# A change to a kernel

A Trainium2 kernel in Tile. Each change is traced through the code before it is run; then its result is given, and at the end why.

## The inputs

From the reference program:

~~~python
D_MODEL = 1024
BATCH = 1
SEQ = 256
DEPTH = 2
CHUNK = 64
Q_BLOCK = 128
MLA_HEADS = 8
Q_LORA = 384
KV_LORA = 256
QK_NOPE = 64
QK_ROPE = 32
V_HEAD = 64
ROPE_THETA = 10000.0
MLSTM_HEADS = 8
MLSTM_HEAD_DIM = 64
MLSTM_W = MLSTM_HEADS * MLSTM_HEAD_DIM
MLSTM_CONV = 4
D_FF = 2816
FFN_CONV = 3
MLA_W = MLA_HEADS * V_HEAD
IN_SIZES = (Q_LORA, KV_LORA, QK_ROPE,
            MLSTM_W, MLSTM_W, MLSTM_W, MLSTM_W,
            MLSTM_HEADS, MLSTM_HEADS,
            D_MODEL, D_MODEL)
IN_COLS = sum(IN_SIZES)
kernel_name = "hybrid_mla_mlstm_convffn_adaln"
_drawn_inputs = setup_inputs
def setup_inputs(seed: int = 0) -> dict:
    key = jax.random.key(seed)
    ks = jax.random.split(key, 32)
    f32 = jnp.float32
    def nrm(k, shape, scale):
        return jax.random.normal(k, shape, f32) * scale
    def gain(k, shape):
        return 1.0 + 0.02 * jax.random.normal(k, shape, f32)
    offsets = jax.random.randint(ks[2], (BATCH, 1), 0, 4096, dtype=jnp.int32)
    positions = offsets + jnp.arange(SEQ, dtype=jnp.int32)[None, :]
    gate_b = jnp.concatenate([
        0.1 * jax.random.normal(ks[12], (DEPTH, MLSTM_HEADS), f32),
        3.0 + 3.0 * jax.random.uniform(ks[13], (DEPTH, MLSTM_HEADS), f32)], axis=-1)
    return {
        "x": nrm(ks[0], (BATCH, SEQ, D_MODEL), 1.0),
        "c": nrm(ks[1], (BATCH, D_MODEL), 1.0),
        "positions": positions,
        "ada_w": nrm(ks[3], (DEPTH, D_MODEL, 6 * D_MODEL), 0.5 * D_MODEL ** -0.5),
        "ada_b": nrm(ks[4], (DEPTH, 6 * D_MODEL), 0.02),
        "norm_mix_w": gain(ks[5], (DEPTH, D_MODEL)),
        "w_in": nrm(ks[6], (DEPTH, D_MODEL, IN_COLS), D_MODEL ** -0.5),
        "q_norm_w": gain(ks[7], (DEPTH, Q_LORA)),
        "kv_norm_w": gain(ks[8], (DEPTH, KV_LORA)),
        "w_uq": nrm(ks[9], (DEPTH, Q_LORA, MLA_HEADS * (QK_NOPE + QK_ROPE)), Q_LORA ** -0.5),
        "w_ukv": nrm(ks[10], (DEPTH, KV_LORA, MLA_HEADS * (QK_NOPE + V_HEAD)), KV_LORA ** -0.5),
        "mlstm_conv_w": nrm(ks[11], (DEPTH, MLSTM_CONV, 2 * MLSTM_W), MLSTM_CONV ** -0.5),
        "mlstm_conv_b": nrm(ks[14], (DEPTH, 2 * MLSTM_W), 0.02),
        "mlstm_gate_b": gate_b,
        "mlstm_head_norm_w": gain(ks[15], (DEPTH, MLSTM_W)),
        "w_br_mla": nrm(ks[16], (DEPTH, MLA_W, D_MODEL), MLA_W ** -0.5),
        "w_br_mlstm": nrm(ks[17], (DEPTH, MLSTM_W, D_MODEL), MLSTM_W ** -0.5),
        "w_out": nrm(ks[18], (DEPTH, D_MODEL, D_MODEL), D_MODEL ** -0.5),
        "norm_ffn_w": gain(ks[19], (DEPTH, D_MODEL)),
        "ffn_w_up": nrm(ks[20], (DEPTH, D_MODEL, 2 * D_FF), D_MODEL ** -0.5),
        "ffn_conv_w": nrm(ks[21], (DEPTH, FFN_CONV, 2 * D_FF), FFN_CONV ** -0.5),
        "ffn_conv_b": nrm(ks[22], (DEPTH, 2 * D_FF), 0.02),
        "ffn_w_down": nrm(ks[23], (DEPTH, D_FF, D_MODEL), D_FF ** -0.5),
        "final_norm_w": gain(ks[24], (D_MODEL,)),
    }
def setup_inputs(seed=0):
    import zlib
    import numpy as np
    out = dict(_drawn_inputs(seed))
    spreads = {}
    factors = {'norm_mix_w': 8.0,
     'q_norm_w': 8.0,
     'kv_norm_w': 8.0,
     'mlstm_conv_b': 64.0,
     'mlstm_head_norm_w': 8.0,
     'norm_ffn_w': 6.136,
     'ffn_conv_b': 6.438,
     'final_norm_w': 8.469}
    for name, (base, spread) in spreads.items():
        noise = np.random.default_rng([zlib.crc32(name.encode()), seed]).standard_normal(out[name].shape)
        drawn = base * np.exp(spread * noise) if base else spread * noise
        out[name] = __import__('jax').numpy.asarray(drawn.astype(out[name].dtype))
    for name, factor in factors.items():
        out[name] = (out[name] * factor).astype(out[name].dtype)
    return out
~~~

## The kernel

This version passes the check below. Parts that the changes do not touch are left out, as marked.

~~~python
import math
from contextlib import ExitStack
import numpy as np
import concourse.bacc as bacc
import concourse.bass as bass
import concourse.tile as tile
from concourse import mybir
from concourse.bass_utils import run_bass_kernel_spmd
F32 = mybir.dt.float32
F32R = mybir.dt.float32r
BF16 = mybir.dt.bfloat16
I32 = mybir.dt.int32
# ... lines 13 to 16 left out
P = 128
T = 256
D = 1024
KB = D // P
DEPTH = 2
NH = 8
# ... lines 23 to 26 left out
_OFF = {}
# ... lines 28 to 30 left out
    _OFF[_k] = _n
    _n += _w
NPP = _n
# ... lines 34 to 40 left out
C_MID = math.fmod(2.0 ** 4 / TWO_PI, 1.0)
D1 = _top_bits(C_MID, 11)
# ... lines 43 to 48 stand in the diff
        self.list, self.raws, self.parts = [], {}, {}
        self.loaded = self.at = 0
# ... lines 51 to 92 stand in the diff
        return self.parts.pop(n)
def hybrid_trunk(ctx, tc, a):
    nc = tc.nc
    pe, act, dve = nc.tensor, nc.scalar, nc.vector
    def pool(name, bufs, space=None):
        if space is None:
# ... lines 99 to 108 stand in the diff
    def nm(s):
        uid[0] += 1
        return f"{s}_{uid[0]}"
    def bank(tag, bufs):
        return psum.tile([P, 512], F32, name=nm(tag), tag=tag, bufs=bufs)
    def mm_bank():
        return bank("mm", 2)
    def aux_bank():
        return bank("aux", 3)
    def num_bank():
        return bank("num", 2)
    def y_bank():
        return bank("yb", 1)
    def w256(dt=F32, tag="w256", bufs=9):
        return work.tile([P, T], dt, name=nm(tag), tag=tag, bufs=bufs)
    def w384(tag="w384", bufs=6):
        return work.tile([P, 384], F32, name=nm(tag), tag=tag, bufs=bufs)
    def w512(tag="w512", bufs=4):
# ... lines 127 to 139 stand in the diff
                next(g)
            except StopIteration:
                sides.remove(g)
    def drain():
        while sides:
            advance()
    def unit(slots, evict=None, ada=()):
        for i, s in enumerate(slots):
            advance()
            W.emit_piece()
            if i in ada:
                pump()
            s()
        if evict is not None:
            spawn(evict)
    def fm_steps(out, w, h, ks, msl, h0=0, start=True, stop=True):
        wh, wl = w
        hh, hl = h
# ... lines 158 to 166 stand in the diff
        tsl = slice(tb * P, tb * P + P)
# ... lines 168 to 189 stand in the diff
                         start=k0 == 0, stop=k0 == 4)
            return run
        return [slot(j, k0) for j in range(2) for k0 in (0, 4)], outs
    mod = [const.tile([P, 48], F32, name=f"mod{l}") for l in range(DEPTH)]
    pp = const.tile([P, DEPTH, NPP], F32, name="pp")
    x = const.tile([P, KB, T], F32, name="x")
    sact = const.tile([P, D], F32, name="sact")
# ... lines 197 to 263 stand in the diff
            q = wt()
            dve.tensor_scalar(q[r_], pr[r_], M0, -M0, ALU.add, ALU.add)
            if first:
                dve.tensor_tensor(f[r_], pr[r_], q[r_], ALU.subtract)
# ... lines 268 to 278 stand in the diff
        dve.scalar_tensor_tensor(f[r_], f[r_], TWO_PI, low[r_], ALU.mult, ALU.add)
        k = wt()
        dve.tensor_scalar(k[r_], f[r_], 1.0 / TWO_PI, M0, ALU.mult, ALU.add)
        dve.tensor_scalar(k[r_], k[r_], -M0, None, ALU.add)
        dve.scalar_tensor_tensor(f[r_], k[r_], -PI_A, f[r_], ALU.mult, ALU.add)
# ... lines 284 to 292 left out
    def rsqrt_cols(v, n):
# ... lines 294 to 297 left out
        scale = 1.0
        for _ in range(3):
            t = small(n)
            y2 = small(n)
            if n <= 2:
                for j in range(n):
                    dve.tensor_scalar(t[:, j:j + 1], y[:, j:j + 1], y[:, j:j + 1], v[:, j:j + 1],
                                      ALU.mult, ALU.mult)
# ... lines 306 to 371 stand in the diff
        AA = mt([P, 2, 16], "AA")
        ealo = mt([P, 2, 8], "ealo")
# ... lines 374 to 396 stand in the diff
                sq = w256()
                act.activation(sq, src, AF.Square)
                dve.tensor_copy(cc_[:, i0 + i, :], src)
                sqs.append(sq)
# ... lines 401 to 407 left out
        def misc_evict(misc):
            act.activation(gt, misc[0:40], AF.Identity, bias=ppc(l, "gb", 0, 0, 40))
            r1 = w256()
            r2 = w256()
            dve.tensor_tensor(r1[64:96], misc[64:96], trig[64:96], ALU.mult)
            dve.tensor_tensor(r2[64:96], misc[96:128], trig[96:128], ALU.mult)
            kr = w256(tag="kr", bufs=1)
            dve.tensor_tensor(kr[64:96], r1[64:96], r2[64:96], ALU.add)
            for p0 in (64, 96):
                nc.gpsimd.dma_start(kall[p0:p0 + 32], kr[64:96].unsqueeze(1).to_broadcast([32, NH, T]))
            o_ = _OFF["hn"]
            dve.tensor_scalar(hnh, pp[:, l, o_:o_ + 4], 0.5, None, ALU.mult)
            yield
        def c_norms():
            v = small(4)
            for c, o, n in ((0, 0, 3), (2, 6, 2)):
# ... lines 424 to 444 stand in the diff
                pe.transpose(b1[:, tb * 40:tb * 40 + 40], gt[:, tb * P:(tb + 1) * P], ident[:40, :40])
# ... lines 446 to 448 left out
            def g8():
                return work.tile([P, 2, 8], F32, name=nm("g8"), tag="g8", bufs=10)
# ... lines 451 to 471 left out
            mg = 1.5 * 2.0 ** 15
# ... lines 473 to 479 stand in the diff
            pe.matmul(cs[:, 16:32], tri, LF[:, 1, :], start=False, stop=True)
            yield
            dve.tensor_copy(CS, cs[:, 0:32].rearrange("p (b g) -> p b g", b=2))
# ... lines 483 to 488 stand in the diff
                pe.transpose(at[0:8, tb * P:(tb + 1) * P], AA[:, tb, 0:8], ident)
            yield
# ... lines 491 to 496 stand in the diff
            for tb in range(2):
                pe.transpose(mt_[:, tb * 8:tb * 8 + 8], M[:, tb * P:(tb + 1) * P], ident[:8, :8])
# ... lines 499 to 503 left out
        def conv_silu(blk0, srcs):
# ... lines 505 to 619 left out
        def mlstm_out(i, nb):
# ... lines 621 to 628 left out
            den = small(8)
# ... lines 630 to 632 left out
            dve.reciprocal(den, den)
            ss = small(8)
            dve.tensor_reduce(ss, sqn, AX.X, ALU.add)
            v = small(8)
# ... lines 637 to 648 stand in the diff
                    pe.transpose(tr[:, b * T + tb * P:b * T + tb * P + P],
                                 hm[:, 4 * tb + 2 * b:4 * tb + 2 * b + 2, :], ident)
            yield
            yy = w512()[:, 0:512]
            dve.scalar_tensor_tensor(v2(yy), tho[:, 2 * i:2 * i + 2, :], 1.0, v2(tr), ALU.add, ALU.mult)
            yield
            for b in range(2):
                blk = 2 * i + b
                act.activation(ylh[:, blk, :], yy[:, b * T:(b + 1) * T], AF.Copy, scale=hnh[:, blk:blk + 1])
            yield
            for b in range(2):
# ... lines 660 to 704 stand in the diff
        def vm_slots(w, b):
            def slot(tb, k0):
                def run():
                    tm_steps(b[:, tb * T:(tb + 1) * T], w, h, range(k0, k0 + 4), tb, slice(0, 256),
                             start=k0 == 0, stop=k0 == 4)
                return run
            return [slot(tb, k0) for tb in range(2) for k0 in (0, 4)]
        def run_filler(i, ada=()):
            w = W.take()
            b = mm_bank()
            if i < 2:
                unit(vm_slots(w, b), vm_evict(i, b), ada)
                return
            def slot(j, k0):
                def run():
                    fm_steps(b[:, j * T:(j + 1) * T], w, h, range(k0, k0 + 4), slice(j * P, (j + 1) * P),
                             start=k0 == 0, stop=k0 == 4)
                return run
            unit([slot(j, k0) for j in range(2) for k0 in (0, 4)], gate_evict(i - 2, b), ada)
        run_filler(0, ada=(0, 2))
        yb = nb = None
        for hd in range(NH):
            if hd % 4 == 0:
# ... lines 728 to 735 stand in the diff
        ml = hpool.tile([P, KB, T], F32R, name=nm("ml"), tag="hl")
        def merge_a(m0, b):
            dst = tga[:, m0:m0 + 2, :]
# ... lines 739 to 747 left out
        for y, merge in (((yah, yal), merge_a), ((ylh, yll), merge_b)):
            for c in range(2):
                w = W.take()
                for q in range(2):
                    b = mm_bank()
                    def slot(j, b=b, w=w, q=q, y=y):
                        def run():
                            fm_steps(b[:, j * T:(j + 1) * T], w, y, range(4),
# ... lines 756 to 773 stand in the diff
            zs = []
            for s, src in enumerate(srcs):
                b = 2 * j + s
                z = w256(tag="z", bufs=4)
                act.activation(z, src, AF.Identity, bias=ppc(l, "fcb", b), scale=ppc(l, "fcw", 3 * b + 2))
# ... lines 779 to 789 left out
            t = w256()
            dve.tensor_tensor(t, g, zs[1], ALU.mult)
# ... lines 792 to 802 stand in the diff
            if s == 0:
                banks[m] = mm_bank()[:, :T]
            def slot(ks, out=banks[m], w=w, s=s):
                def run():
                    fm_steps(out, w, (gh, gl), ks, slice(0, P), h0=hb * s,
# ... lines 808 to 817 stand in the diff
            p, q = 2 * mp, 2 * mp + 1
            order += [(p, 0), (q, 0), (p, 1), (q, 1)] if mp < 3 else [(p, 0), (p, 1), (q, 0), (q, 1)]
        return order
    for l in range(DEPTH):
        for ci in range(7):
# ... lines 823 to 826 left out
        for ci in range(7, 19):
            W.add(a["w_in"][l, ci], KB, 256)
        for k in ("w_bra", "w_brl"):
            for c in range(2):
                W.add(a[k][l, c], 4, 512)
        for c in range(4):
            W.add(a["w_out"][l, c], KB, 256)
        for j in range(FB):
# ... lines 835 to 883 stand in the diff
    return np.moveaxis(v.reshape(v.shape[:-1] + (nb, P)), -1, -2)
def _pack(w, cols):
    K, M = w.shape
    w = w.reshape(K // P, P, M // cols, cols).transpose(2, 1, 0, 3)
    return np.ascontiguousarray(w.reshape(M // cols, P, (K // P) * cols))
# ... lines 889 to 894 left out
    cst = np.zeros((P, 2 * P), np.float32)
# ... lines 896 to 900 left out
    csts = np.zeros((P, 2), np.float32)
    csts[:, 0] = (10000.0 ** (-np.arange(16) / 16.0)).astype(np.float32)[i % 16]
    csts[:, 1] = np.where(i % 32 < 16, -1.0, 1.0)
    sel = np.zeros((40, NH), np.float32)
    for h in range(NH):
        sel[h, h] = 1.0
        sel[32 + h, h] = 1.0
    mrow = np.zeros((1, 2 * P), np.float32)
# ... lines 909 to 913 left out
    cq, ckv, kr, q, k, v, o, im, fm, ga, gl = [np.arange(off[j], off[j + 1]) for j in range(11)]
# ... lines 915 to 918 left out
    cols = []
# ... lines 920 to 928 left out
def _layout(i):
# ... lines 930 to 935 left out
    pp = np.zeros((P, DEPTH, NPP), np.float32)
# ... lines 937 to 940 left out
    for l in range(DEPTH):
# ... lines 942 to 955 left out
        put("fin", l, _blocks(i["final_norm_w"], 8))
# ... lines 957 to 964 stand in the diff
    out["w_ukv"] = per_layer(lambda l: _pack(i["w_ukv"][l][:, ukv_cols], 1024)[0])
    out["w_bra"] = per_layer(lambda l: _pack(i["w_br_mla"][l], 512))
    out["w_brl"] = per_layer(lambda l: _pack(i["w_br_mlstm"][l], 512))
    out["w_out"] = per_layer(lambda l: _pack(i["w_out"][l], 256))
# ... lines 969 to 985 left out
~~~

## The check

Each version is built for the chip and then run in the instruction-level simulator with its race detector on. The run must end, and the outputs must be finite and agree with the reference within bounds. A version can fail by a data race, a semaphore race, a deadlock, NaN or inf, wrong values, a read of memory that it has not written, or a refusal by the build. The simulator fills memory that was never written with NaN and refuses most reads of bytes that still belong to an earlier tile. Tile gives a tile its slot at its first write; tiles of one tag take their slots in the order in which the code first writes them, while other ready work may be reordered; a deadlock over slots is found when the kernel is built. The race detector takes semaphore waits and drains, with what follows from them, as order. Queue order serves between TensorE's matmuls and transposes, except in the row-tile case below; on another engine it does not order a compute instruction's write after an earlier compute instruction's read, whatever the distance. It also counts as data races, when nothing orders them, two engines on one PSUM bank and 32-partition quadrant, reads included; two matmuls from different row tiles of one tiling mode into one bank and quadrant; and two Pool instructions in which different Q7 cores both read or both write the same 16 partitions, the cores being counted from each operand's start partition. A wait on an engine's compute instruction covers its earlier compute instructions. Most reads of SBUF or PSUM bytes last written under another tensor's name are refused, padding included.

## Change 1, to the kernel above

~~~diff
--- before.py
+++ after.py
@@ -43,6 +43,16 @@
 D2 = C_MID - D1
 PI_A = 6.28125
 PI_B = TWO_PI - PI_A
+RSQ_SCALE = -2.0 * (-2.0 * (-2.0) ** 3) ** 3
+class _Part:
+    def __init__(self, nk, m):
+        self.nk, self.m, self.cut, self.tiles = nk, m, (nk + 1) // 2, []
+    def cols(self, i):
+        return (self.cut if i == 0 else self.nk - self.cut) * self.m
+    def at(self, k, sl):
+        i = int(k >= self.cut)
+        o = (k - i * self.cut) * self.m
+        return self.tiles[i][:, o + sl.start:o + sl.stop]
 class _Weights:
     def __init__(self, nc, raw, hi, lo, nm, ahead):
         self.nc, self.raw, self.hi, self.lo, self.nm, self.ahead = nc, raw, hi, lo, nm, ahead
@@ -51,42 +61,59 @@
         self.pieces = []
     def add(self, src, nk, m):
         self.list.append((src, nk, m))
-    def raw_tile(self, src, cols):
-        t = self.raw.tile([P, 2048], F32, name=self.nm("raw"), tag="raw")
-        self.nc.sync.dma_start(t[:, :cols], src)
-        return t
     def load_to(self, n):
         while self.loaded < min(n, len(self.list)):
             src, nk, m = self.list[self.loaded]
-            self.raws[self.loaded] = self.raw_tile(src, nk * m)
+            part = _Part(nk, m)
+            c0 = 0
+            for i in range(2):
+                c = part.cols(i)
+                t = self.raw.tile([P, 1024], F32, name=self.nm("raw"), tag="raw")
+                self.nc.sync.dma_start(t[:, :c], src[:, c0:c0 + c])
+                part.tiles.append(t)
+                c0 += c
+            self.raws[self.loaded] = part
             self.loaded += 1
-    def queue_split(self, n):
+    def queue_split(self, n, spare=None):
         if n >= len(self.list) or n in self.parts:
             return
         self.load_to(n + 1)
         src, nk, m = self.list[n]
         raw = self.raws.pop(n)
-        hi = self.hi.tile([P, 2048], F32R, name=self.nm("whi"), tag="whi")
-        lo = self.lo.tile([P, 2048], F32R, name=self.nm("wlo"), tag="wlo")
-        cols = nk * m
-        cut = (nk + 1) // 2 * m
-        def piece(c0, c1):
+        hi, lo = _Part(nk, m), _Part(nk, m)
+        def piece(i):
             def emit():
-                self.nc.scalar.copy(hi[:, c0:c1], raw[:, c0:c1])
-                self.nc.vector.tensor_tensor(lo[:, c0:c1], raw[:, c0:c1], hi[:, c0:c1].bitcast(F32),
-                                             ALU.subtract)
+                c = raw.cols(i)
+                r = raw.tiles[i][:, :c]
+                if spare:
+                    h = spare.tile([P, 1024], F32R, name=self.nm("shi"))
+                    l = spare.tile([P, 1024], F32R, name=self.nm("slo"))
+                else:
+                    h = self.hi.tile([P, 1024], F32R, name=self.nm("whi"), tag="whi")
+                    l = self.lo.tile([P, 1024], F32R, name=self.nm("wlo"), tag="wlo")
+                self.nc.scalar.copy(h[:, :c], r)
+                self.nc.vector.tensor_tensor(l[:, :c], r, h[:, :c].bitcast(F32), ALU.subtract)
+                hi.tiles.append(h)
+                lo.tiles.append(l)
             return emit
-        self.pieces += [piece(0, cut), piece(cut, cols)]
-        self.parts[n] = (hi[:, :cols].rearrange("p (k m) -> p k m", k=nk),
-                         lo[:, :cols].rearrange("p (k m) -> p k m", k=nk))
+        self.pieces += [piece(0), piece(1)]
+        self.parts[n] = (hi, lo)
     def emit_piece(self):
         if self.pieces:
             self.pieces.pop(0)()
+    def flush(self):
+        while self.pieces:
+            self.emit_piece()
+    def take_now(self, spare):
+        n = self.at
+        self.queue_split(n, spare)
+        self.flush()
+        self.at += 1
+        return self.parts.pop(n)
     def take(self):
         n = self.at
         self.queue_split(n)
-        while self.pieces:
-            self.emit_piece()
+        self.flush()
         self.at += 1
         self.load_to(n + 1 + self.ahead)
         self.queue_split(n + 1)
@@ -99,10 +126,12 @@
             return ctx.enter_context(tc.tile_pool(name=name, bufs=bufs))
         return ctx.enter_context(tc.tile_pool(name=name, bufs=bufs, space=space))
     const = pool("const", 1)
-    wraw = pool("wraw", 3)
-    whi = pool("whi", 3)
-    wlo = pool("wlo", 2)
+    wraw = pool("wraw", 5)
+    wada = pool("wada", 2)
+    whi = pool("whi", 5)
+    wlo = pool("wlo", 4)
     hpool = pool("hpool", 1)
+    upool = pool("upool", 1)
     work = pool("work", 1)
     psum = pool("psum", 1, PSUM)
     uid = [0]
@@ -127,13 +156,19 @@
         return work.tile([P, 520], F32, name=nm(tag), tag=tag, bufs=bufs)
     def small(n, dt=F32, bufs=16):
         return work.tile([P, n], dt, name=nm("sm"), tag=f"sm{n}", bufs=bufs)
+    def u_tile(tag):
+        return upool.tile([P, KB, T + 2], F32R, name=nm(tag), tag=tag)
     def v2(t):
         return t.rearrange("p (n t) -> p n t", n=2)
     W = _Weights(nc, wraw, whi, wlo, nm, ahead=2)
     sides = []
-    background = []
+    background, later, done = [], [], set()
     def spawn(g):
         sides.append(g)
+    def delayed(n, g):
+        for _ in range(n):
+            yield
+        yield from g
     def advance():
         for g in list(sides):
             try:
@@ -158,9 +193,9 @@
         for i, k in enumerate(ks):
             first = start and i == 0
             last = stop and i == len(ks) - 1
-            pe.matmul(out, wh[:, k, msl], hh[:, h0 + k, :], start=first, stop=False)
-            pe.matmul(out, wh[:, k, msl], hl[:, h0 + k, :], start=False, stop=False)
-            pe.matmul(out, wl[:, k, msl], hh[:, h0 + k, :], start=False, stop=last)
+            pe.matmul(out, wh.at(k, msl), hh[:, h0 + k, :], start=first, stop=False)
+            pe.matmul(out, wh.at(k, msl), hl[:, h0 + k, :], start=False, stop=False)
+            pe.matmul(out, wl.at(k, msl), hh[:, h0 + k, :], start=False, stop=last)
     def tm_steps(out, w, h, ks, tb, csl, start=True, stop=True):
         wh, wl = w
         hh, hl = h
@@ -168,22 +203,24 @@
         for i, k in enumerate(ks):
             first = start and i == 0
             last = stop and i == len(ks) - 1
-            pe.matmul(out, hh[:, k, tsl], wh[:, k, csl], start=first, stop=False)
-            pe.matmul(out, hl[:, k, tsl], wh[:, k, csl], start=False, stop=False)
-            pe.matmul(out, hh[:, k, tsl], wl[:, k, csl], start=False, stop=last)
-    def pair_slots(w, h, first=False):
-        if first:
-            outs = [mm_bank()[:, :T], mm_bank()[:, :T]]
-            def slot(ks, start, stop):
+            pe.matmul(out, hh[:, k, tsl], wh.at(k, csl), start=first, stop=False)
+            pe.matmul(out, hl[:, k, tsl], wh.at(k, csl), start=False, stop=False)
+            pe.matmul(out, hh[:, k, tsl], wl.at(k, csl), start=False, stop=last)
+    def pair_slots(w, h, outs=None, split=False):
+        if outs:
+            def slot(ks):
                 def run():
                     for k in ks:
                         for j in range(2):
                             fm_steps(outs[j], w, h, [k], slice(j * P, (j + 1) * P),
                                      start=k == 0, stop=k == KB - 1)
                 return run
-            return [slot(range(2 * i, 2 * i + 2), 0, 0) for i in range(4)], outs
-        b = mm_bank()
-        outs = [b[:, :T], b[:, T:2 * T]]
+            return [slot(range(2 * i, 2 * i + 2)) for i in range(4)], outs
+        if split:
+            outs = [mm_bank()[:, :T], mm_bank()[:, :T]]
+        else:
+            b = mm_bank()
+            outs = [b[:, :T], b[:, T:2 * T]]
         def slot(j, k0):
             def run():
                 fm_steps(outs[j], w, h, range(k0, k0 + 4), slice(j * P, (j + 1) * P),
@@ -197,67 +234,63 @@
     def ppc(l, key, i, p0=0, p1=P):
         o = _OFF[key] + i
         return pp[p0:p1, l, o:o + 1]
-    half_open = []
+    def ada_block(l, ci, tiles):
+        raw = tiles.tile([P, D], F32, name=nm("ada"), tag="ada")
+        nc.sync.dma_start(raw, a["ada"][l, ci])
+        dve.scalar_tensor_tensor(raw, raw, 0.5, sact, ALU.mult, ALU.mult, accum_out=mod[l][:, ci:ci + 1])
     def pump():
-        if half_open:
-            raw, l, ci = half_open.pop()
-            b = 1
-        elif background:
-            l, ci = background.pop(0)
-            raw = W.raw_tile(a["ada"][l, ci], 2048)
-            b = 0
-            half_open.append((raw, l, ci))
-        else:
+        if not background:
             return
-        v = raw[:, b * D:(b + 1) * D]
-        dve.scalar_tensor_tensor(v, v, 0.5, sact, ALU.mult, ALU.mult,
-                                 accum_out=mod[l][:, 2 * ci + b:2 * ci + b + 1])
-        if b and ci % 4 == 3:
-            s = ci // 4
+        l, ci = background.pop(0)
+        ada_block(l, ci, wada)
+        if ci % 8 == 7:
+            s = ci // 8
             cols = mod[l][:, 8 * s:8 * s + 8]
             o = _OFF["adab"] + 8 * s
             dve.tensor_tensor(cols, cols, pp[:, l, o:o + 8], ALU.add)
+            done.add((l, s))
             if s == 2:
                 dve.tensor_scalar(cols, cols, 0.5, None, ALU.mult)
     setup_stack = ExitStack()
     setup = setup_stack.enter_context(tc.tile_pool(name="setup", bufs=1))
-    posi = setup.tile([P, T], I32, name="posi")
-    nc.sync.dma_start(posi[64:128, :], a["pos"])
-    csts = setup.tile([P, 2], F32, name="csts")
-    nc.sync.dma_start(csts, a["csts"])
+    trig = const.tile([P, T], F32, name="trig")
+    trigq = const.tile([P, T], F32, name="trigq")
+    csts = const.tile([P, 2], F32, name="csts")
     crep = setup.tile([P, D], F32, name="crep")
     nc.sync.dma_start(crep, a["c"])
     nc.sync.dma_start(x, a["x"])
+    nc.scalar.dma_start(trigq[64:128, :].bitcast(I32), a["pos"])
+    nc.scalar.dma_start(csts, a["csts"])
     cst = const.tile([P, 2 * P], F32, name="cst")
-    nc.scalar.dma_start(cst, a["cst"])
-    nc.scalar.dma_start(pp, a["pp"])
+    nc.sync.dma_start(cst, a["cst"])
+    nc.sync.dma_start(pp, a["pp"])
     ident = cst[:, 0:P]
     tri = cst[:, P:2 * P]
+    identq = const.tile([P, P], F32, name="identq")
+    dve.tensor_scalar(identq, ident, 1.0 / RSQ_SCALE, None, ALU.mult)
     ones = const.tile([P, P], F32, name="ones")
     dve.memset(ones, 1.0)
     halfpi = const.tile([P, 1], F32, name="halfpi")
     dve.memset(halfpi, math.pi / 2)
     act.activation(sact, crep, AF.Tanh, scale=0.5)
     dve.scalar_tensor_tensor(sact, sact, 1.0, crep, ALU.add, ALU.mult)
-    trig = const.tile([P, T], F32, name="trig")
-    trigq = const.tile([P, T], F32, name="trigq")
     qscale = 96.0 ** -0.5
     def rotary_tables():
         r_ = slice(64, 128)
         M0 = 1.5 * 2.0 ** 23
         def wt():
-            return setup.tile([P, T], F32, name=nm("ang"), tag="ang", bufs=6)
+            return w256()
         ang = wt()
-        dve.tensor_scalar(ang[r_], posi[r_], csts[64:128, 0:1], None, ALU.mult)
+        dve.tensor_scalar(ang[r_], trigq[r_].bitcast(I32), csts[64:128, 0:1], None, ALU.mult)
         big = wt()
         dve.tensor_scalar(big[r_], ang[r_], M0 * 2.0 ** 16, -M0 * 2.0 ** 16, ALU.add, ALU.add)
         rem = wt()
         dve.tensor_tensor(rem[r_], ang[r_], big[r_], ALU.subtract)
         mid = wt()
         dve.tensor_scalar(mid[r_], rem[r_], M0 * 2.0 ** 4, -M0 * 2.0 ** 4, ALU.add, ALU.add)
-        low = setup.tile([P, T], F32, name="ang_low")
+        low = wt()
         dve.tensor_tensor(low[r_], rem[r_], mid[r_], ALU.subtract)
-        f = setup.tile([P, T], F32, name="ang_f")
+        f = wt()
         def turns(src, c, first):
             pr = wt()
             dve.tensor_scalar(pr[r_], src[r_], c, None, ALU.mult)
@@ -268,11 +301,14 @@
             else:
                 dve.tensor_tensor(pr[r_], pr[r_], q[r_], ALU.subtract)
                 dve.tensor_tensor(f[r_], f[r_], pr[r_], ALU.add)
+        yield
         turns(big, C1 * 2.0 ** -16, True)
+        yield
         turns(big, C2 * 2.0 ** -16, False)
         dve.scalar_tensor_tensor(f[r_], big[r_], C3 * 2.0 ** -16, f[r_], ALU.mult, ALU.add)
         turns(mid, D1 * 2.0 ** -4, False)
         dve.scalar_tensor_tensor(f[r_], mid[r_], D2 * 2.0 ** -4, f[r_], ALU.mult, ALU.add)
+        yield
         q = wt()
         dve.tensor_scalar(q[r_], f[r_], M0, -M0, ALU.add, ALU.add)
         dve.tensor_tensor(f[r_], f[r_], q[r_], ALU.subtract)
@@ -306,66 +342,116 @@
             else:
                 dve.tensor_tensor(t, y, y, ALU.mult)
                 dve.tensor_tensor(t, t, v, ALU.mult)
-            dve.scalar_tensor_tensor(y2, t, -3.0 * scale * scale, y, ALU.add, ALU.mult)
+            last = dve.scalar_tensor_tensor(y2, t, -3.0 * scale * scale, y, ALU.add, ALU.mult)
             scale = -2.0 * scale ** 3
             y = y2
-        return y, 1.0 / scale
-    def bcast_diag(y, n):
-        y, f = y
-        dg = w512()
+        assert scale == RSQ_SCALE
+        return y, last.ins
+    def bcast_mm(y, n):
+        bc = aux_bank()
         for j in range(n):
-            dve.tensor_scalar(dg[:, j * P:(j + 1) * P], ident, y[:, j:j + 1], f, ALU.mult, ALU.mult)
-        return dg
-    def bcast_mm(dg, n):
-        bc = aux_bank()
-        pe.matmul(bc[:, :n * P], ones, dg[:, :n * P], start=True, stop=True)
+            pe.matmul(bc[:, j * P:(j + 1) * P], y[:, j:j + 1].to_broadcast([P, P]), identq,
+                      start=True, stop=True)
         return bc
     def stat_mm(stat, k, sq):
         for tb in range(2):
             c = tb * KB + k
             pe.matmul(stat[:, c:c + 1], sq[:, tb * P:(tb + 1) * P], ones[:, 0:1], start=True, stop=True)
-    def x_rstd(stat):
+    class _Norm:
+        pass
+    def norm_start(l=None, wkey=None, sh=None, sc=None):
+        n = _Norm()
+        n.l, n.sh, n.stat, n.left = l, sh, num_bank(), KB
+        n.rs = n.h = n.u = None
+        if l is not None:
+            assert done >= {(l, sh), (l, sc)}
+            o = _OFF[wkey]
+            n.am = const.tile([P, 8], F32, name=nm("am"), tag="am", bufs=2)
+            dve.scalar_tensor_tensor(n.am, mod[l][:, 8 * sc:8 * sc + 8], 1.0, pp[:, l, o:o + 8],
+                                     ALU.add, ALU.mult)
+            uh, ul = n.u = u_tile("ua"), u_tile("ub")
+            shs = mod[l][:, 8 * sh:8 * sh + 8].unsqueeze(2).to_broadcast([P, KB, 2])
+            act.copy(uh[:, :, T:T + 2], shs)
+            dve.tensor_tensor(ul[:, :, T:T + 2], shs, uh[:, :, T:T + 2].bitcast(F32), ALU.subtract)
+        return n
+    def x_evict(b, src, gate, n):
+        dve.scalar_tensor_tensor(x[:, b, :], src, gate, x[:, b, :], ALU.mult, ALU.add)
+        yield
+        if n.u:
+            uh, ul = n.u
+            am = n.am[:, b:b + 1]
+            act.activation(uh[:, b, :T], x[:, b, :], AF.Copy, scale=am)
+        sq = w256()
+        act.activation(sq, x[:, b, :], AF.Square)
+        yield
+        if n.u:
+            dve.scalar_tensor_tensor(ul[:, b, :T], x[:, b, :], am, uh[:, b, :T].bitcast(F32),
+                                     ALU.mult, ALU.subtract)
+        stat_mm(n.stat, b, sq)
+        n.left -= 1
+    def rs_cols(stat):
         v = small(2)
         dve.tensor_reduce(v, stat[:, :2 * KB].rearrange("p (b k) -> p b k", b=2), AX.X, ALU.add)
         dve.tensor_scalar(v, v, 1.0 / D, EPS, ALU.mult, ALU.add)
-        return bcast_mm(bcast_diag(rsqrt_cols(v, 2), 2), 2)
-    def x_evict(b, src, gate, stat):
-        dve.scalar_tensor_tensor(x[:, b, :], src, gate, x[:, b, :], ALU.mult, ALU.add)
+        return rsqrt_cols(v, 2)[0]
+    def rs_tile(y):
+        bc = bcast_mm(y, 2)
+        rs = work.tile([P, T], F32, name=nm("rs"), tag="rs", bufs=1)
+        act.copy(rs, bc[:, :T])
+        return rs
+    def norm_rest(n):
+        while n.left:
+            yield
+        y = rs_cols(n.stat)
+        for _ in range(3):
+            yield
+        n.rs = rs_tile(y)
+        if n.l is None:
+            return
         yield
-        sq = w256()
-        act.activation(sq, x[:, b, :], AF.Square)
-        yield
-        stat_mm(stat, b, sq)
-    def split_h(t, hh, hl):
-        act.copy(hh, t)
-        dve.tensor_tensor(hl, t, hh.bitcast(F32), ALU.subtract)
-    def x_norm(l, wkey, sh, sc, rs):
-        o = _OFF[wkey]
-        am = small(8)
-        dve.scalar_tensor_tensor(am, mod[l][:, 8 * sc:8 * sc + 8], 1.0, pp[:, l, o:o + 8],
-                                 ALU.add, ALU.mult)
         hh = hpool.tile([P, KB, T], F32R, name=nm("hh"), tag="hh")
         hl = hpool.tile([P, KB, T], F32R, name=nm("hl"), tag="hl")
         ts = {}
         for k in range(KB + 1):
             if k < KB:
                 ts[k] = w256()
-                bias = mod[l][:, 8 * sh + k:8 * sh + k + 1]
-                dve.scalar_tensor_tensor(ts[k], x[:, k, :], am[:, k:k + 1], rs[:, :T], ALU.mult, ALU.mult)
+                bias = mod[n.l][:, 8 * n.sh + k:8 * n.sh + k + 1]
+                dve.scalar_tensor_tensor(ts[k], x[:, k, :], n.am[:, k:k + 1], n.rs, ALU.mult, ALU.mult)
                 act.activation(hh[:, k, :], ts[k], AF.Identity, bias=bias)
             if k:
-                bias = mod[l][:, 8 * sh + k - 1:8 * sh + k]
+                bias = mod[n.l][:, 8 * n.sh + k - 1:8 * n.sh + k]
                 dve.scalar_tensor_tensor(hl[:, k - 1, :], ts[k - 1], bias, hh[:, k - 1, :].bitcast(F32),
                                          ALU.add, ALU.subtract)
-        return hh, hl
-    def mixer(l, mx, rs):
+            if k % 3 == 2:
+                yield
+        n.h = hh, hl
+    def norm_h(n):
+        while n.h is None:
+            advance()
+        return n.h
+    def u_banks(i):
+        outs = (mm_bank(), mm_bank()) if i == 0 else (num_bank(), y_bank())
+        return [b[:, :T + 2] for b in outs]
+    def u_evict(n, outs, then):
+        while n.rs is None:
+            yield
+        ts = []
+        for o in outs:
+            shc = small(1)
+            act.copy(shc, o[:, T:T + 1])
+            t = w256()
+            dve.tensor_tensor(t, o[:, :T], n.rs, ALU.mult)
+            ts.append((t, shc))
+        for t, shc in ts:
+            dve.tensor_scalar(t, t, shc, None, ALU.add)
+        yield from then([t for t, _ in ts])
+    def mixer(l, n, begun):
         def sub(name):
             st = ExitStack()
             return st, st.enter_context(tc.tile_pool(name=f"{name}{l}", bufs=1, reuse_waits="tile"))
         def mt(shape, name, dt=F32):
             return mx.tile(shape, dt, name=nm(name), tag=name)
-        h = x_norm(l, "nm", 0, 1, rs)
-        gt = mt([40, T], "gt")
+        mx_stack, mx = sub("mx")
         II = mt([P, 2, 16], "II")
         LF = mt([P, 2, 16], "LF")
         CS = mt([P, 2, 16], "CS")
@@ -374,23 +460,20 @@
         floor = mt([P, 2, 8], "floor")
         vaug = mt([P, 2, NH, 65], "vaug")
         gs = mt([P, 2, 40], "gs")
-        ats = mt([8, T], "ats")
-        M = mt([8, T], "M")
         hnh = mt([P, 4], "hnh")
         qm = mt([P, 4, T], "qm")
         km = mt([P, 4, T], "km")
         tho = mt([P, 4, T], "tho")
-        tga = mt([P, 8, T], "tga")
-        yah = mt([P, 4, T], "yah", F32R)
-        yal = mt([P, 4, T], "yal", F32R)
         kall = mt([P, NH, T], "kall")
         qall = mt([P, NH, T], "qall")
         vv = mt([P, 2, 512], "vv")
         stA, sA = sub("cqkv")
-        ch = sA.tile([P, 5, T], F32R, name=nm("ch"), tag="ch")
-        cl = sA.tile([P, 5, T], F32R, name=nm("cl"), tag="cl")
+        gt = sA.tile([40, T], F32, name=nm("gt"), tag="gt")
+        ats = sA.tile([8, T], F32, name=nm("ats"), tag="ats")
+        M = sA.tile([8, T], F32, name=nm("M"), tag="M")
         cc_ = sA.tile([P, 5, T], F32, name=nm("cqkv"), tag="cqkv")
-        cbank = num_bank()
+        cbank = bank("aux", 3)
+        ch, cl = [], []
         def c_evict(i0, srcs):
             sqs = []
             for i, src in enumerate(srcs):
@@ -424,21 +507,24 @@
                 dve.tensor_reduce(v[:, c:c + 2], cbank[:, o:o + 2 * n].rearrange("p (b k) -> p b k", b=2),
                                   AX.X, ALU.add)
                 dve.tensor_scalar(v[:, c:c + 2], v[:, c:c + 2], 1.0 / (n * P), EPS, ALU.mult, ALU.add)
-            dg = bcast_diag(rsqrt_cols(v, 4), 4)
-            yield
-            bc = bcast_mm(dg, 4)
-            yield
+            y, _ = rsqrt_cols(v, 4)
+            yield
+            yield
+            bc = bcast_mm(y, 4)
+            yield
+            ch.append(u_tile("ua")[:, 0:5, :T])
+            cl.append(u_tile("ub")[:, 0:5, :T])
             ts = []
             for i in range(5):
                 t = w256()
                 wcol = ppc(l, "qn", i) if i < 3 else ppc(l, "kvn", i - 3)
                 bsl = bc[:, 0:T] if i < 3 else bc[:, T:2 * T]
                 dve.scalar_tensor_tensor(t, cc_[:, i, :], wcol, bsl, ALU.mult, ALU.mult)
-                act.copy(ch[:, i, :], t)
+                act.copy(ch[0][:, i, :], t)
                 ts.append(t)
             yield
             for i in range(5):
-                dve.tensor_tensor(cl[:, i, :], ts[i], ch[:, i, :].bitcast(F32), ALU.subtract)
+                dve.tensor_tensor(cl[0][:, i, :], ts[i], ch[0][:, i, :].bitcast(F32), ALU.subtract)
         def gates():
             b1 = aux_bank()
             for tb in range(2):
@@ -473,7 +559,8 @@
             for src, dst in ((lf, LF), (iT, II)):
                 dve.tensor_scalar(dst[:, :, 0:8], src, mg, -mg, ALU.add, ALU.add)
                 dve.tensor_tensor(dst[:, :, 8:16], src, dst[:, :, 0:8], ALU.subtract)
-            yield
+            for _ in range(6):
+                yield
             cs = aux_bank()
             pe.matmul(cs[:, 0:16], tri, LF[:, 0, :], start=True, stop=True)
             pe.matmul(cs[:, 16:32], ones, LF[:, 0, :], start=True, stop=False)
@@ -483,6 +570,7 @@
             dve.tensor_tensor(AA, II, CS, ALU.subtract)
             act.activation(ealo, AA[:, :, 8:16], AF.Exp)
             yield
+            yield
             dve.tensor_copy(vaug[:, :, :, 64], ealo)
             at = aux_bank()
             for tb in range(2):
@@ -491,6 +579,7 @@
             dve.tensor_copy(ats, at[0:8, :T])
             dve.tensor_tensor_scan(M, ats, ats, 0.0, ALU.max, ALU.max)
             act.copy(mr[0:8], M)
+            yield
             yield
             dve.tensor_tensor(mr[32:40], M, mr[0:8].bitcast(F32), ALU.subtract)
             mt_ = aux_bank()
@@ -637,12 +726,13 @@
             dve.tensor_tensor(v, den, den, ALU.mult)
             dve.tensor_tensor(v, v, ss, ALU.mult)
             dve.tensor_scalar(v, v, 1.0 / 64, EPS, ALU.mult, ALU.add)
-            y, f = rsqrt_cols(v, 8)
+            y, _ = rsqrt_cols(v, 8)
             fac = small(8)
-            dve.scalar_tensor_tensor(fac, den, f, y, ALU.mult, ALU.mult)
+            dve.scalar_tensor_tensor(fac, den, 1.0 / RSQ_SCALE, y, ALU.mult, ALU.mult)
             hm = w512()[:, 0:512].rearrange("p (h d) -> p h d", h=8)
             dve.tensor_tensor(hm, num, fac.unsqueeze(2).to_broadcast([P, 8, 64]), ALU.mult)
-            yield
+            for _ in range(3):
+                yield
             tr = aux_bank()
             for tb in range(2):
                 for b in range(2):
@@ -660,45 +750,58 @@
                 blk = 2 * i + b
                 dve.scalar_tensor_tensor(yll[:, blk, :], yy[:, b * T:(b + 1) * T], hnh[:, blk:blk + 1],
                                          ylh[:, blk, :].bitcast(F32), ALU.mult, ALU.subtract)
-        slots, outs = pair_slots(W.take(), h, first=True)
-        unit(slots, c_evict(0, outs))
-        slots, outs = pair_slots(W.take(), h)
-        unit(slots, c_evict(2, outs), ada=(2,))
-        slots, outs = pair_slots(W.take(), h)
-        unit(slots, c_evict(4, outs[:1]), ada=(2,))
-        spawn(misc_evict(outs[1]))
+        if begun:
+            h = begun[0]
+            for i in range(2):
+                spawn(c_evict(2 * i, begun[1][i]))
+            spawn(c_evict(4, begun[1][2][:1]))
+            spawn(misc_evict(begun[1][2][1]))
+            spawn(conv_silu(0, begun[1][3]))
+        else:
+            spawn(norm_rest(n))
+            for i in range(2):
+                slots, outs = pair_slots(W.take(), n.u, u_banks(i))
+                unit(slots, u_evict(n, outs, lambda ts, i=i: c_evict(2 * i, ts)))
+            h = norm_h(n)
+            slots, outs = pair_slots(W.take(), h, [mm_bank()[:, :T], mm_bank()[:, :T]])
+            unit(slots, c_evict(4, outs[:1]))
+            spawn(misc_evict(outs[1]))
         for i in range(4):
-            slots, outs = pair_slots(W.take(), h)
-            unit(slots, conv_silu(2 * i, outs))
+            if i or not begun:
+                slots, outs = pair_slots(W.take(), h)
+                unit(slots, conv_silu(2 * i, outs))
             if i == 0:
-                spawn(c_norms())
-                spawn(gates())
+                spawn(delayed(2 if begun else 0, c_norms()))
+                spawn(delayed(2 if begun else 0, gates()))
         for c in range(2):
             w = W.take()
             for hp in range(2):
-                b = mm_bank()
+                b = num_bank()
                 def slot(j, b=b, w=w, hp=hp):
                     def run():
-                        fm_steps(b[:, j * T:(j + 1) * T], w, (ch, cl), range(3),
+                        fm_steps(b[:, j * T:(j + 1) * T], w, (ch[0], cl[0]), range(3),
                                  slice((2 * hp + j) * P, (2 * hp + j + 1) * P))
                     return run
                 unit([slot(0), slot(1)], uq_evict(4 * c + 2 * hp, b))
         w = W.take()
         for hp in range(2):
             b = mm_bank()
-            def slot():
+            def slot(b=b, hp=hp):
                 for j in range(2):
-                    fm_steps(b[:, j * T:(j + 1) * T], w, (ch, cl), range(2),
+                    fm_steps(b[:, j * T:(j + 1) * T], w, (ch[0], cl[0]), range(2),
                              slice((2 * hp + j) * P, (2 * hp + j + 1) * P), h0=3)
             unit([slot], uk_evict(hp, b))
-        ckv = (ch[:, 3:5, :], cl[:, 3:5, :])
+        ckv = (ch[0][:, 3:5, :], cl[0][:, 3:5, :])
         for tb in range(2):
-            b = mm_bank()
-            def slot():
+            b = num_bank()
+            def slot(b=b, tb=tb):
                 tm_steps(b, w, ckv, range(2), tb, slice(512, 1024))
             unit([slot], uv_evict(tb, b))
         stA.close()
         st2, s2 = sub("mls")
+        tga = u_tile("ua").bitcast(F32)[:, :, :T]
+        ya = u_tile("ub")
+        yah, yal = ya[:, 0:4, :T], ya[:, 4:8, :T]
         tgl = s2.tile([P, 8, T], F32, name=nm("tgl"), tag="tgl")
         ylh = s2.tile([P, 4, T], F32R, name=nm("ylh"), tag="ylh")
         yll = s2.tile([P, 4, T], F32R, name=nm("yll"), tag="yll")
@@ -728,8 +831,8 @@
                 yb = y_bank()
                 nb = (num_bank(), num_bank())
             spawn(mlstm_head(hd, nb))
-            spawn(mla_head(hd, yb))
-            run_filler(1 + hd, ada=(0, 1, 2))
+            spawn(delayed(2, mla_head(hd, yb)))
+            run_filler(1 + hd, ada=(0, 2))
         for i in range(9, 12):
             run_filler(i, ada=(0, 2))
         mh = hpool.tile([P, KB, T], F32R, name=nm("mh"), tag="hh")
@@ -756,18 +859,25 @@
                                      slice((2 * q + j) * P, (2 * q + j + 1) * P))
                         return run
                     unit([slot(0), slot(1)], merge(4 * c + 2 * q, b), ada=(0,))
-        stat = num_bank()
+        assert (l, 2) in done
+        n = norm_start(l, "nf", 3, 4)
+        late = []
         for c in range(4):
-            slots, outs = pair_slots(W.take(), (mh, ml))
-            unit(slots, ada=(0, 2) if c < 3 else ())
+            slots, outs = pair_slots(W.take(), (mh, ml), split=(c in (0, 3)))
+            if c == 0:
+                slots = [slots[0], slots[2], slots[1], slots[3]]
             for j in range(2):
                 m = 2 * c + j
-                spawn(x_evict(m, outs[j], mod[l][:, 16 + m:17 + m], stat))
-        drain()
+                ev = x_evict(m, outs[j], mod[l][:, 16 + m:17 + m], n)
+                unit(slots[2 * j:2 * j + 2], ev if c else None, ada=(0,) if c < 3 else ())
+                late.append(ev)
+                if c == 0 and j == 1:
+                    for g in late:
+                        spawn(g)
         st2.close()
-        return x_rstd(stat)
-    def ffn(l, fx, rs):
-        h = x_norm(l, "nf", 3, 4, rs)
+        mx_stack.close()
+        return n
+    def ffn(l, fx, n):
         gh = fx.tile([P, FB, T], F32R, name=nm("gh"), tag="gh")
         gl = fx.tile([P, FB, T], F32R, name=nm("gl"), tag="gl")
         def evict(j, srcs):
@@ -792,11 +902,19 @@
             act.copy(gh[:, j, :], t)
             yield
             dve.tensor_tensor(gl[:, j, :], t, gh[:, j, :].bitcast(F32), ALU.subtract)
+        spawn(norm_rest(n))
         for j in range(FB):
-            slots, outs = pair_slots(W.take(), h, first=(j == 0))
+            if j < 2:
+                slots, outs = pair_slots(W.take(), n.u, u_banks(j))
+                unit(slots, u_evict(n, outs, lambda ts, j=j: evict(j, ts)))
+                continue
+            h = norm_h(n)
+            slots, outs = pair_slots(W.take(), h, [mm_bank()[:, :T], mm_bank()[:, :T]] if j == 2 else None)
             unit(slots, evict(j, outs), ada=(3,) if j % 2 else ())
         hb = FB // 2
-        stat = num_bank()
+        while len(background) > len(later):
+            pump()
+        n = norm_start(l + 1, "nm", 0, 1) if l + 1 < DEPTH else norm_start()
         banks = {}
         for m, s in down_order():
             w = W.take()
@@ -808,10 +926,9 @@
                              start=s == 0 and ks[0] == 0, stop=s == 1 and ks[-1] == hb - 1)
                 return run
             unit([slot(range(0, 4)), slot(range(4, 8)), slot(range(8, hb))],
-                 x_evict(m, banks[m], mod[l][:, 40 + m:41 + m], stat) if s else None,
-                 ada=(1,) if s else (0, 2))
-        drain()
-        return x_rstd(stat)
+                 x_evict(m, banks[m], mod[l][:, 40 + m:41 + m], n) if s else None,
+                 ada=(1,))
+        return n
     def down_order():
         order = []
         for mp in range(KB // 2):
@@ -835,49 +952,95 @@
             W.add(a["w_up"][l, j], KB, 256)
         for m, s in down_order():
             W.add(a["w_down"][l, m, s], FB // 2, P)
-    stat = num_bank()
-    rotary_tables()
-    for k in range(KB):
-        sq = w256()
-        act.activation(sq, x[:, k, :], AF.Square)
-        stat_mm(stat, k, sq)
-    rs = x_rstd(stat)
-    background.extend((0, ci) for ci in (4, 5, 6, 7))
-    for _ in range(8):
-        pump()
-    background.extend((0, ci) for ci in (0, 1, 2, 3))
-    for _ in range(8):
-        pump()
+    mrow = setup.tile([1, 2 * P], F32, name="mrow")
+    nc.scalar.dma_start(mrow, a["mrow"])
+    self32 = setup.tile([40, NH], F32, name="self32")
+    nc.scalar.dma_start(self32, a["sel"])
     cst2 = setup.tile([P, 384], F32, name="cst2")
     nc.scalar.dma_start(cst2, a["mask"])
-    self32 = setup.tile([40, NH], F32, name="self32")
-    nc.scalar.dma_start(self32, a["sel"])
-    mrow = setup.tile([1, 2 * P], F32, name="mrow")
-    nc.scalar.dma_start(mrow, a["mrow"])
-    identr = const.tile([P, P], F32R, name="identr")
-    act.copy(identr, ident)
-    maskr = const.tile([P, 384], F32R, name="maskr")
-    act.copy(maskr, cst2)
     selr = const.tile([40, NH], F32R, name="selr")
     act.copy(selr, self32)
     mrowb = const.tile([1, 2 * P], BF16, name="mrowb")
     act.copy(mrowb, mrow)
     mr = const.tile([40, T], F32R, name="mr")
     dve.memset(mr.bitcast(F32), 0.0)
+    act_c = const.tile([P, KB], F32, name="act_c")
+    ccol = setup.tile([P, KB], F32, name="ccol")
+    nc.scalar.dma_start(ccol, a["ccol"])
+    act.activation(act_c, ccol, AF.Tanh, scale=0.5)
+    dve.scalar_tensor_tensor(act_c, act_c, 1.0, ccol, ALU.add, ALU.mult)
+    dve.tensor_scalar(act_c, act_c, 0.5, None, ALU.mult)
+    stat = aux_bank()
+    for k in range(KB):
+        sq = w256()
+        act.activation(sq, x[:, k, :], AF.Square)
+        stat_mm(stat, k, sq)
+    rs = rs_tile(rs_cols(stat))
+    ada0 = setup_stack.enter_context(tc.tile_pool(name="ada0", bufs=4))
+    wset = setup_stack.enter_context(tc.tile_pool(name="wset", bufs=1))
+    hh = hpool.tile([P, KB, T], F32R, name=nm("hh"), tag="hh")
+    hl = hpool.tile([P, KB, T], F32R, name=nm("hl"), tag="hl")
+    m0 = mod[0]
+    ob, on = _OFF["adab"], _OFF["nm"]
+    shb = y_bank()
+    begun = []
+    W0 = []
+    spawn(rotary_tables())
+    for k in range(KB):
+        advance()
+        fresh = {0: 2, 2: 1, 4: 1}.get(k, 0)
+        for _ in range(fresh):
+            W.load_to(W.at + 1)
+            W0.append(W.take_now(wset if len(W0) > 1 else None))
+            get = (mm_bank, num_bank, aux_bank, aux_bank)[len(begun)]
+            begun.append([get()[:, :T] for _ in range(2 if len(begun) < 3 else 1)])
+        raw = ada0.tile([P, D], F32, name=nm("ada"), tag="ada")
+        nc.sync.dma_start(raw, a["ada0"][k])
+        ada_block(0, 8 + k, wada)
+        for i in range(KB):
+            pe.matmul(shb[:, k:k + 1], raw[:, i * P:(i + 1) * P], act_c[:, i:i + 1],
+                      start=i == 0, stop=i == KB - 1)
+        dve.tensor_tensor(m0[:, k:k + 1], shb[:, k:k + 1], pp[:, 0, ob + k:ob + k + 1], ALU.add)
+        dve.scalar_tensor_tensor(m0[:, 8 + k:9 + k], m0[:, 8 + k:9 + k], pp[:, 0, ob + 8 + k:ob + 9 + k],
+                                 ones[:, 0:1], ALU.add, ALU.add)
+        dve.tensor_tensor(m0[:, 8 + k:9 + k], m0[:, 8 + k:9 + k], pp[:, 0, on + k:on + k + 1], ALU.mult)
+        t = w256()
+        dve.scalar_tensor_tensor(t, x[:, k, :], m0[:, 8 + k:9 + k], rs, ALU.mult, ALU.mult)
+        act.activation(hh[:, k, :], t, AF.Identity, bias=m0[:, k:k + 1])
+        dve.scalar_tensor_tensor(hl[:, k, :], t, m0[:, k:k + 1], hh[:, k, :].bitcast(F32),
+                                 ALU.add, ALU.subtract)
+        for u, (w, outs) in enumerate(zip(W0, begun)):
+            new = u >= len(W0) - fresh
+            for j, out in enumerate(outs):
+                fm_steps(out, w, (hh, hl), range(0 if new else k, k + 1), slice(j * P, (j + 1) * P),
+                         start=new or k == 0, stop=k == KB - 1)
+    identr = const.tile([P, P], F32R, name="identr")
+    act.copy(identr, ident)
+    maskr = const.tile([P, 384], F32R, name="maskr")
+    act.copy(maskr, cst2)
+    begun[3].append(y_bank()[:, :T])
+    fm_steps(begun[3][1], W0[3], (hh, hl), range(KB), slice(P, 2 * P))
     setup_stack.close()
+    n = None
     for l in range(DEPTH):
-        for s in (2, 4, 3, 5) :
-            background.extend((l, 4 * s + i) for i in range(4))
+        for s in (2, 4, 3, 5):
+            if l == 0:
+                background.extend((l, 8 * s + i) for i in range(8))
         if l + 1 < DEPTH:
             for s in (1, 0):
-                background.extend((l + 1, 4 * s + i) for i in range(4))
-        with tc.tile_pool(name=f"mx{l}", bufs=1, reuse_waits="tile") as mx:
-            rs = mixer(l, mx, rs)
+                background.extend((l + 1, 8 * s + i) for i in range(8))
+            later.extend((l + 1, 8 * s + i) for s in (2, 4, 3, 5) for i in range(8))
+            background.extend(later)
+        else:
+            later.clear()
+        n = mixer(l, n, ((hh, hl), begun) if l == 0 else None)
         with tc.tile_pool(name=f"fx{l}", bufs=1, reuse_waits="tile") as fx:
-            rs = ffn(l, fx, rs)
+            n = ffn(l, fx, n)
+    spawn(norm_rest(n))
+    drain()
     for k in range(KB):
         t = w256()
-        dve.scalar_tensor_tensor(t, x[:, k, :], ppc(0, "fin", k), rs[:, :T], ALU.mult, ALU.mult)
+        dve.scalar_tensor_tensor(t, x[:, k, :], ppc(0, "fin", k), n.rs, ALU.mult, ALU.mult)
         nc.sync.dma_start(a["out"][:, k, :], t)
 def _blocks(v, nb):
     v = np.asarray(v)
@@ -957,8 +1120,9 @@
     out["pp"] = pp
     def per_layer(f):
         return np.stack([f(l) for l in range(DEPTH)])
-    out["ada"] = per_layer(lambda l: np.ascontiguousarray(
-        i["ada_w"][l].T.reshape(24, 2, P, D).transpose(0, 2, 1, 3).reshape(24, P, 2 * D)))
+    out["ccol"] = np.ascontiguousarray(i["c"].reshape(KB, P).T)
+    out["ada0"] = _pack(i["ada_w"][0][:, :D], P)
+    out["ada"] = per_layer(lambda l: np.ascontiguousarray(i["ada_w"][l].T).reshape(48, P, D))
     win_cols, uq_cols, ukv_cols = _w_in_columns(), _w_uq_columns(), _w_ukv_columns()
     out["w_in"] = per_layer(lambda l: _pack(_take(i["w_in"][l], win_cols), 256))
     out["w_uq"] = per_layer(lambda l: _pack(i["w_uq"][l][:, uq_cols], 512))
~~~

### Trace

1. The diff, in order.
- `_Part` and `_Weights`: 2048-column tiles become halves of 1024. wraw 5, whi 5, wlo 4, and a new wada 2.
- `upool`: tags "ua" and "ub", [P, 8, 258] F32R.
- `pair_slots`: explicit `outs`, and `split`.
- `pump`: one 1024-wide block per call, with a `done` set.
- Rotary scratch moves to w256; positions load into `trigq`.
- `bcast_mm`: a stride-0 stationary operand against `identq`.
- Norms are deferred (`norm_start`, `norm_rest`, `u_evict`) and the drains are removed.
- Mixer: gt, ats, M move to pool cqkv; tga, yah, yal move to upool; cbank moves to aux; extra yields and delays.
- Prologue: `begun` starts four w_in chunks, with new inputs ccol and ada0.

2. Weight halves. w_in nk=8, m=256: cut 4, 1024 columns each. w_uq nk=3, m=512: cut 2, 1024 and 512. w_ukv nk=2, m=1024: 1024 each. w_down nk=11, m=128: 768 and 640. `at` subtracts `i * self.cut`, so indices stay inside the tile. `take` flushes before use, so `tiles` is filled.

3. Scale constant. Three passes give -2, 16, -8192, and `RSQ_SCALE` is -2·(16)³ = -8192, so the assert holds. `bcast_mm` gives out[m, n] = y[n]/RSQ_SCALE, the former factor. Both operands are F32 in SBUF and each j has its own columns.

4. ada0. `_pack(..., P)` gives raw[p, i·128+m] = w[i·128+p, k·128+m], and `ccol` is c[i·128+p]. Summing over i gives shift block k. `act_c` is (tanh+1)·c·0.5, which is silu. The scale column comes from `ada_block(0, 8 + k)`, then plus bias, plus 1, times nm. Each shb column finishes its group before the next `start`, so cleared bits do no harm.

5. Are the prologue banks enough? mm 2 + aux 3 + num 2 + yb 1 = 8. begun[0] takes both mm, begun[1] both num. Aux first holds stat and the rs broadcast, both consumed before k=2. begun[2] then takes two aux and begun[3] one. `begun[3].append(y_bank())` follows shb's last read. New chunks run `range(0, k + 1)` with start, old ones only k. Each output owns a bank, so no open group is cleared.
Weights: the first two chunks use 4 whi and all 4 wlo; the next two use wset. Does bufs=1 make those tiles share? They have unique names; the passing list of `mod{l}` tiles in a bufs=1 pool needs distinct slots by name, and both are live.

6. cbank is a fourth aux tile while three are held by begun. Its first matmul waits for a release. No cycle.

7. Pump count, mixer 0: 2 + 8·2 + 3·2 = 24, covering sections 2, 4, 3, so `(l, 2) in done` holds with room. Merges add 8, making 32. `norm_start(l, "nf", 3, 4)` passes. w_out adds 6 (38), FFN odd j from 3 to 21 adds 10 (48). Background began at 32+16+32 = 80, so 32 remain, equal to `later`, and (1,0), (1,1) are done. Down adds 16; the last 16 (sections 3 and 5 of layer 1) end in mixer 1, whose first 24 pumps precede its norm_start. All asserts hold.

8. Are u columns traced as written before their read? x_evict(7) is spawned after the last unit. The next unit calls `advance()` before each slot: first x, second uh, third ul and stat_mm. k=6,7 are read in slot 3, after the fourth advance. Blocks 0 to 6 are earlier. Columns T:T+2 are written in norm_start. N=258 fits one bank. The result t·rs plus W·shift is the normed projection, so the algebra holds.

9. Deferral deadlock? u_banks hold mm×2, num and yb until n.rs; stat holds the other num. `norm_rest` needs only stat and an aux. `norm_h` advances every side until h exists, and the mm banks are read out before j=2 needs them. `left` reaches 0 because the x_evicts stand in `sides` and every advance steps them.

10. Slots of "ua"/"ub": u is read in two units, then ch/cl written, then tga/ya, then the next u. norm_start may be traced while the last merge_b reads of tga are pending, yet those reads do not depend on the new u, so the scheduler can place them first. hh/hl: `begun`'s h, then mh/ml, then the FFN h, each written after the former's readers.

11. w256 scratch. Rotary keeps big, mid, low, f across yields: 4 of 9, plus loop t, pr and q. Rotation in strict order would block, but slots come from a free pool; the old 6-buffer "ang" tag, with big and mid live over later pr and q, needed the same.

12. Pool close before gates ends? After its spawn come 12 conv advances, 8 uq, 2 uk, 2 uv = 24 in either layer. Visible waits: delay 2, six, then 1+2+1+2 before M's transpose, plus a few in hidden lines. M is last read by advance 17. Hidden yields would have to number over about eight to put that read behind the close.

13. c=1,2 of w_out: both halves share one bank, and j=0 is read out before j=1 accumulates. The first group is complete, and same-tensor bank tracking orders the engines. At c=0 the groups interleave in two banks thanks to `split`.

14. Space in setup. const about 22,900; weights 20480+8192+20480+16384 = 65,536; hpool 16,384; upool 16,512; visible work about 35,600 with small tiles padded. Setup is 6,720 + ada0 16,384 + wset 32,768 = 55,872. The sum is about 212,800 against about 208 KiB. The old mixer peak, 57,376 + 16,384 inside its pools, comes to about 212,000, so hidden work tags must be small. Parts are left out (NPP, other small tags), so the total cannot be settled. The new mixer peak is lower, about 54,300 inside.

15. Weighing. No printed line fails. The tightest place is setup space, then the yield counts around `stA.close()`. The riskiest new access is the read of uh/ul block 7 in slot 3, closed by the three advances before it. The forecast is a pass, with a build refusal for space as the leading alternative.

Verdict before the run: it passes the check (chance of passing: 75 in 100).

### Result

The version passed the check.

## Why change 1 passed

A near version read memory that it had not written, or went out of bounds:

~~~text
RuntimeError: Attempt to read data for sbuf tensor trig_90 (id: 11) accessed memory that's uninitialized
~~~

From that version to this one:

~~~diff
--- before.py
+++ after.py
@@ -986,5 +986,7 @@
     begun = []
     W0 = []
+    spawn(rotary_tables())
     for k in range(KB):
+        advance()
         fresh = {0: 2, 2: 1, 4: 1}.get(k, 0)
         for _ in range(fresh):
@@ -1021,5 +1023,4 @@
     setup_stack.close()
     n = None
-    spawn(rotary_tables())
     for l in range(DEPTH):
         for s in (2, 4, 3, 5):
~~~

The easiest place to break is the rotary table `trig`, now filled by a generator. `rotary_tables` prints three `yield` lines, and its last piece can run at the fourth advance at the earliest; the stores into `trig` are in lines left out. Its first reader, `misc_evict`, has its only printed `yield` at its end, so one advance traces `dve.tensor_tensor(r1[64:96], misc[64:96], trig[64:96], ALU.mult)` and the `trig[96:128]` read.

This version puts `spawn(rotary_tables())` before the prologue loop and `advance()` inside it. Eight trips give eight advances, more than the four printed pieces need, before the mixer spawns `misc_evict(begun[2][1])`.

The near version spawned the generator after `setup_stack.close()`. With `begun` set, the mixer spawns the evictions with no advance between. The first advance then ran one rotary piece and the whole of `misc_evict`. `trig` was read before any write of it was traced, so no dependency could put the write ahead of the read; the message says `sbuf tensor trig_90` is `uninitialized`. The message does not name the reading instruction: `misc_evict` is the likely one. The deciding rule comes from the code: a generator's write must be traced before its read. The check refuses most reads of unwritten memory, this one included.

On a chip. No chip run of this version is shown, and a pass in the simulator leaves that open.

The trace in hindsight. The forecast was right. No step decided the real risk: step 6 says the evictions "need trig" but never counts rotary pieces against advances, and step 11 treats the rotary code only as scratch slots. Step 15 ranked block 7 of the u tiles as riskiest instead. The recounts hold: 24, 32, 38 and 48 pumps against 80 queued leave 32; RSQ_SCALE is -8192; 24 advances follow the gates spawn; setup is 55,872 bytes. The pass settles the doubts on setup space (step 14), on hidden yields before `stA.close()` (step 12), and on slot order in steps 10 and 11. Steps 12 and 14 rested on left-out lines, step 11 on an inference about slot choice from the old "ang" tag.

To carry over. When a table's computation becomes a generator advanced piece by piece, count its pieces against the advances before its first reader is traced, including readers that do all their work in one piece.
